# A change to a kernel

A Trainium2 kernel in raw Bass. Each change is traced through the code before it is run; then its result is given, and at the end why.

## The inputs

From the reference program:

~~~python
D_MODEL = 1024
BATCH = 1
SEQ = 512
DEPTH = 1
N_META = 16
BLOCK = 128
MLA_HEADS = 8
QK_NOPE = 64
QK_ROPE = 32
V_HEAD = 64
Q_LORA = 256
KV_LORA = 128
ROPE_THETA = 10000.0
MLA_WIDTH = MLA_HEADS * V_HEAD
CONV_CH = 512
CONV_K = 31
CONV_WIDTH = CONV_CH
MIX_WIDTH = MLA_WIDTH + CONV_WIDTH
IN_COLS = 2 * CONV_CH + Q_LORA + KV_LORA + QK_ROPE
N_KEYS = 128
N_EXPERTS = N_KEYS * N_KEYS
PEER_HEADS = 8
PEER_DK = 128
PEER_DK_HALF = PEER_DK // 2
PEER_TOPK = 16
PEER_CHUNK = 128
NORM_EPS = 1e-6
N_HEADS = 16
HEAD_DIM = 64
ATTN_WIDTH = N_HEADS * HEAD_DIM
KV_LATENT = 128
IDX_HEADS = 8
IDX_DIM = 64
TOPK_MAX = 256
Q_BLOCK = 128
RNN_WIDTH = 1024
RNN_BLOCKS = 16
RNN_BLOCK_DIM = RNN_WIDTH // RNN_BLOCKS
CONV_WIDTH_2 = 4
LRU_C = 8.0
SPLITS = (ATTN_WIDTH, KV_LATENT, IDX_HEADS * IDX_DIM, IDX_DIM, IDX_HEADS, ATTN_WIDTH, RNN_WIDTH, RNN_WIDTH, 2 * D_MODEL)
IN_WIDTH = sum(SPLITS)
_drawn_inputs = setup_inputs
def setup_inputs(seed=0):
    out = dict(first_inputs(seed))
    for name, value in second_inputs(seed + 1).items():
        if name != "x":
            out[name + "_2"] = value
    return out
def setup_inputs(seed=0):
    import zlib
    import numpy as np
    out = dict(_drawn_inputs(seed))
    spreads = {}
    factors = {'g_q': 3.404,
     'g_conv_ln': 2.803,
     'b_conv_ln': 3.157,
     'g_out_attn': 3.22,
     'g_out_conv': 3.092,
     'g_ffn_norm': 5.393,
     'norm_gain_2': 3.874,
     'b_merge_2': 28.15,
     'kv_norm_gain_2': 8.0,
     'idx_ln_gain_2': 5.772,
     'idx_ln_bias_2': 6.702,
     'conv_b_2': 7.345,
     'b_rg_a_2': 64.0,
     'b_rg_x_2': 64.0,
     'final_norm_gain_2': 31.141}
    for name, (base, spread) in spreads.items():
        noise = np.random.default_rng([zlib.crc32(name.encode()), seed]).standard_normal(out[name].shape)
        drawn = base * np.exp(spread * noise) if base else spread * noise
        out[name] = __import__('jax').numpy.asarray(drawn.astype(out[name].dtype))
    for name, factor in factors.items():
        out[name] = (out[name] * factor).astype(out[name].dtype)
    return out
~~~

## The kernel

This version passes the check below. Parts that the changes do not touch are left out, as marked.

~~~python
from contextlib import ExitStack
import numpy as np
import concourse.bass as bass
from concourse import mybir
F32 = mybir.dt.float32
F32R = mybir.dt.float32r
BF16 = mybir.dt.bfloat16
U32 = mybir.dt.uint32
ALU = mybir.AluOpType
ACT = mybir.ActivationFunctionType
AX = mybir.AxisListType
D = 1024
META = 16
S = 512
T = META + S
# ... lines 16 to 31 left out
SPILLED = 9
DENSE_AT = (0, 2, 4, 7, 9, 11, 14)
ORDER = []
for _n in range(N_GROUPS):
    _dense = sum(_n > _d for _d in DENSE_AT)
    ORDER.append(SPILLED + _dense if _n in DENSE_AT else _n - _dense)
FETCH = 128
REST = S - FETCH
BLOCKS = REST // 32
# ... lines 41 to 46 stand in the diff
SC = 1.0 / (96.0 ** 0.5)
W_IN, W_OUT, W_Q, W_SPILL, W_EXP = 0, 12, 20, 28, 28 + 8 * SPILLED
W_IDX = W_EXP + 8 * (N_GROUPS - SPILLED) + 8 * N_GROUPS
W_BRANCH = W_IDX + 6
W_RNN = W_BRANCH + 8 * 3
W_L2 = W_RNN + 8
N_TILES = W_L2 + 8 * 5
def expert_steps():
    for i in range(8):
# ... lines 56 to 84 left out
class Signal:
    def __init__(self, sem, step=1):
        self.sem, self.step = sem, step
        self.count, self.counts, self.planned = 0, {}, False
    def tell(self, *events):
        self.count += self.step
        for event in events:
            self.counts[event] = self.count
        return self.sem, self.step
    def at(self, *event):
        event = event[0] if len(event) == 1 else event
        return self.sem, self.counts[event] if self.planned else 1
class Plan:
    def step(self, *args, **kwargs):
        return self
    wait_ge = then_inc = dma_start = matmul = transpose = activation = copy = mul = sqrt = memset = step
    tensor_tensor = tensor_scalar = scalar_tensor_tensor = tensor_tensor_scan = tensor_reduce = step
    tensor_copy = reciprocal = max = max_index = match_replace = indirect_dma_start = step
def build_program(nc, hT, wstream, gains, consts, trig, w_uq, w_ukv, keys, w_uk, w_uv, w_rg, u_rows, v_rows, out):
# ... lines 104 to 107 left out
    def signal(name, step=1):
        s = Signal(ctx.enter_context(nc.semaphore(name)), step)
        signals.append(s)
        return s
    def sb(stack, name, shape, dt=F32):
        return stack.enter_context(nc.sbuf_tensor(name, shape, dt))
# ... lines 114 to 138 left out
    sq = [sb(ctx, f"sq{i}", [128, T]) for i in range(2)]
    tmps = tmp + sq
# ... lines 141 to 144 left out
    hx = [h[:, k, META:T] for k in range(KT)]
# ... lines 146 to 148 left out
    A = ExitStack()
    trg = sb(A, "trg", [128, T])
    uq = sb(A, "uq", [128, 2048])
    ukv = sb(A, "ukv", [128, 1024])
    cq = sb(A, "cq", [128, 3, T])
    cqn = sb(A, "cqn", [128, 3, T])
    kr = sb(A, "kr", [128, T])
    hc = sb(A, "hc", [128, 4, PADC + T])
    vt = sb(A, "vt", [128, 5, 512])
    kTh = [sb(A, f"kTh{i}", [128, T]) for i in range(2)]
    qTh = [sb(A, f"qTh{i}", [128, 512]) for i in range(2)]
    Pb = [sb(A, f"P{i}", [128, T]) for i in range(4)]
    PTb = [sb(A, f"PT{i}", [128, 640]) for i in range(3)]
# ... lines 162 to 168 stand in the diff
    kTh += [below_XH[:, 4, :], below_XH[:, 5, :]]
    qTh += [below_XH[:, 6, 0:512], below_XH[:, 7, 0:512]]
    A.close()
    P = ExitStack()
    fetched = [sb(P, f"fetched{i}", [128, D]) for i in range(NEARLY)]
    iota_psum = wide[1][:, 0:128]
    eidx = diag[:, 0, :].bitcast(U32)
    egate, eact, eweight = diag[:, 1, :], diag[:, 2, :], diag[:, 3, :]
    B = ExitStack()
# ... lines 178 to 203 left out
    hots.append((*(x[:, 0:512].rearrange("p (i c) -> p i c", i=4) for x in sq), None))
# ... lines 205 to 212 left out
    P.close()
# ... lines 214 to 252 left out
    eP = [sq[0][:, 0:512], sq[1][:, 0:512], eP[0][:, :], eP[1][:, :], rb[:, 0:512],
# ... lines 254 to 260 left out
    ld_gn, ld_cst, ld_trg, ld_uq, ld_ukv = (signal(f"ld_{x}", 16) for x in ("gn", "cst", "trg", "uq", "ukv"))
# ... lines 262 to 275 left out
    z_out, rope_step, latent_norm = signal("z_out"), signal("rope_step"), signal("latent_norm")
    gate_in, gate_sig, conv_in = signal("gate_in"), signal("gate_sig"), signal("conv_in")
    tap_dve, tap_mm, tap_w, conv_out = signal("tap_dve"), signal("tap_mm"), signal("tap_w"), signal("conv_out")
    v_mm, v_made = signal("v_mm"), signal("v_made")
    qk_mm, qk_act, qk_dve = signal("qk_mm"), signal("qk_act"), signal("qk_dve")
    scored, row_max, softened, recip, normed = (signal(x) for x in ("scored", "row_max", "softened", "recip", "normed"))
# ... lines 282 to 305 left out
    UNITS = [(2 * pair + p, qt) for pair in range(4)
# ... lines 307 to 311 left out
    RELUED = [tmp[1], tmp[2], sq[0], rb, tmp[0]]
# ... lines 313 to 334 left out
            return row % NEARLY, row - NEARLY if row >= NEARLY else None
        x = row - EARLY_PICKS
        return x % NFETCH, row - NEARLY if x < NEARLY else row - NFETCH if x >= NFETCH else None
    def conv_schedule():
        at, taps = {}, []
        def some(slot, n):
            for _ in range(min(n, len(taps))):
                at.setdefault(slot, []).append(taps.pop(0))
        for c in range(4):
# ... lines 344 to 357 stand in the diff
        tile = [0]
        bank_freed = {}
        def take(bank, *freed):
            for s, event in bank_freed.get(bank, ()):
                pe.wait_ge(*s.at(event))
            bank_freed[bank] = freed
        ring = [0]
        def next_bank(name, *freed):
            b = ring[0] % 4
            ring[0] += 1
            take(b, *freed)
# ... lines 369 to 381 left out
        def product(xh, xl, chunks, names, freed, x_ready=None):
# ... lines 383 to 387 left out
            for j, ((a, b), bank) in enumerate(zip(chunks, bs)):
                end = [("tile", n)] if j == len(chunks) - 1 else []
                passes(bank[:, 0:b - a], n % NSPLIT, xh, xl, a, b, x_ready if j == 0 else None, range(KT), 0,
                       names[j], *end)
        def ones_sums(src, n, bank, col, first, name, rows=128, last=False):
# ... lines 393 to 433 left out
        ones_sums(sq[0], T, wide[0], 0, False, "in", last=True)
        take("wide1", (rb_ready, "in"))
        broadcast("in", T, wide[1])
        product(XH, XL, *halves_of(("in", 2), (z_out, ("in", 2))))
        product(XH, XL, *halves_of(("in", 3), (z_out, ("in", 3))))
        pe.wait_ge(*squared.at("q", 0))
        pe.wait_ge(*mean.at("in", 1))
        ones_sums(acc0, T, wide[0], 0, True, ("q", "acc"))
        pe.wait_ge(*squared.at("q", 1))
        ones_sums(sq[1], T, wide[0], 0, False, "q", last=True)
        pe.wait_ge(*squared.at("kv", 0))
# ... lines 445 to 451 stand in the diff
            mm.then_inc(*qk_mm.tell(("q", hd)))
        def project_k(pair, half, bank=banks[2], key=2):
            a, b = CH[half]
            take(key, (qk_act, ("k", pair, half)))
            pe.matmul(bank[:, 0:b - a], ukv[:, pair * 128:pair * 128 + 128], cqn[:, 2, a:b], start=True,
                      stop=True).then_inc(*qk_mm.tell(("k", pair, half)))
        def scores(n):
            hd, qt = UNITS[n]
            cols, d0 = META + 128 * (qt + 1), META + 128 * qt
            wb, qb, kb = wide[n % 2], qTh[hd % 4], kTh[hd % 4]
            take(f"wide{n % 2}", (softened, n))
# ... lines 463 to 472 stand in the diff
                               skip_group_check=True)
            mm.then_inc(*scored.tell(n))
        def turn(n):
            qt = UNITS[n][1]
            P = Pb[n % 4]
            pe.wait_ge(*normed.at(n))
            take(0, (turned_out, n))
            pe.transpose(wide[0][0:META, 640:768], P[:, 0:META], ident)
            for i in range(qt + 1):
                mm = pe.transpose(banks[0][:, i * 128:i * 128 + 128], P[:, META + i * 128:META + i * 128 + 128], ident)
            mm.then_inc(*turned.tell(n))
        def values(*units):
            hd, qt = UNITS[units[0]]
            if qt == 0:
                take(3, (squared, ("oa", hd // 2)), (x_lo_dve, ("oa", hd // 2)))
# ... lines 488 to 490 left out
            for v, pt, o in two:
                pe.matmul(o, v[0:META, 0, :], pt[0:META, 512:640], start=True, stop=False, skip_group_check=True)
# ... lines 493 to 499 left out
        for c in range(4):
            product(XH, XL, *halves_of(("a", c), (gate_in, ("v", c))))
            if c == 0:
                take("wide1", (latent_norm, 1))
# ... lines 504 to 512 left out
            if c == 0:
                pe.wait_ge(*mean.at("kv", 1))
                take("wide0", (latent_norm, 2))
                broadcast("kv", T, wide[0])
            if c == 1:
                pe.wait_ge(*ld_uq.at("uq"))
                pe.wait_ge(*ld_ukv.at("ukv"))
                pe.wait_ge(*latent_norm.at(2))
                for i, (a, m) in enumerate([(0, META)] + [(META + 128 * i, 128) for i in range(4)]):
                    bank = next_bank(("v", i), (v_made, i))
                    pe.matmul(bank[0:m, :], cqn[:, 2, a:a + m], ukv[:, 512:1024], start=True, stop=True).then_inc(*v_mm.tell(i))
            if c == 2:
                project_k(0, 1, wide[1], "wide1")
                project_q(1, wide[0], "wide0")
# ... lines 527 to 552 stand in the diff
        for n in range(len(UNITS) + 4):
            if 1 < n < len(UNITS):
                scores(n)
            if n > 0:
                next(conv_mms, None)
            if 0 <= n - 3 < len(UNITS):
                turn(n - 3)
            if n < 24:
                pair, step = n // 8 + 1, n % 8
                if step in (0, 2):
                    project_q(2 * pair + step // 2)
                elif step in (4, 5):
                    project_k(pair, step - 4)
            if n == 5:
                pe.wait_ge(*v_made.at(4))
# ... lines 568 to 574 stand in the diff
            n = W_OUT + 4 * half + m // 2
            if m % 2 == 0:
                pe.wait_ge(*w_hi.at(n))
                pe.wait_ge(*w_lo.at(n))
            bank = next_bank(("out", half, m), (h_added, ("out", 1, m)) if half else (out_scaled, m))
            passes(bank[:, :], n % NSPLIT, XH, XL, 0, 512, x_ready, range(4 * half, 4 * half + 4),
                   4 * (m % 2 - half), ("out", half, m), *([("tile", n)] if m % 2 else []))
        def attention_ready(k):
            return (x_hi, ("oa", k)), (x_lo_dve, ("oa", k))
        def conv_ready(k):
            return (x_hi, ("oc", k - 4)), ((x_lo_pool, x_lo_dve)[k % 2], ("oc", k - 4))
        for m in range(8):
            half_out(0, m, attention_ready if m == 0 else None)
            if m == 0:
                pe.wait_ge(*softened.at(31))
                pe.wait_ge(*added.at("oa", 2))
# ... lines 591 to 605 stand in the diff
            half_out(1, m, conv_ready if m == 0 else None)
        tile[0] = W_Q
        def raw_ready(k):
            return (x_hi, ("raw", k)), (x_lo_dve, ("raw", k))
        for m in range(8):
            product(GH, GL, *full(("qp", m), (qp_made, m)), x_ready=raw_ready if m == 0 else None)
            if m == 0:
                pe.wait_ge(*rb_ready.at("oc"))
                pe.wait_ge(*added.at("ffn", 6))
                ones_sums(tmp[0], 512, wide[0], 0, True, ("ffn", "acc"))
                pe.wait_ge(*squared.at("ffn", 7))
                ones_sums(sq[0], 512, wide[0], 0, False, "ffn", last=True)
# ... lines 618 to 696 left out
        ones_sums(sq[0], 512, wide[0], 0, False, "fin", last=True)
        pe.wait_ge(*squared.at("fin2", 7))
        ones_sums(sq[1], 512, wide[0], 8, False, "fin2", last=True)
# ... lines 700 to 702 left out
        bank = next_bank("wx", (idx_out, ("wx",)))
# ... lines 704 to 708 left out
        bank = next_bank("mean", (idx_step, "centred"))
# ... lines 710 to 737 left out
        for pair in range(4):
# ... lines 739 to 773 left out
        for b in range(4):
            take(b)
# ... lines 776 to 787 left out
        def scores2(n):
            hd, qt = UNITS2[n]
            cols = 128 * (qt + 1)
# ... lines 791 to 794 left out
            pe.matmul(SB[n % 2][:, 0:cols], qlr_of(hd)[:, qt * 128:qt * 128 + 128], ckvT[:, 0:cols], start=True,
# ... lines 796 to 847 left out
        pe.wait_ge(*added.at("end", 6))
        ones_sums(tmp[0], 512, wide[0], 0, True, ("end", "acc"))
        pe.wait_ge(*squared.at("end", 7))
        ones_sums(sq[0], 512, wide[0], 0, False, "end", last=True)
        broadcast("end", 512, wide[1])
# ... lines 853 to 880 left out
    def scalar(act):
# ... lines 882 to 908 left out
        def square_in(k):
            if k > 2:
                act.wait_ge(*added.at("in", k - 2))
            square(acc0 if k == 0 else sq[(k - 1) % 2][:, :], h[:, k, :], "in", k)
# ... lines 913 to 929 left out
        act.mul(inv512[:, :], ones, 1.0 / 512.0).then_inc(*consts_made.tell("inv512"))
        act.mul(inv64[:, :], ones, 1.0 / 64.0).then_inc(*consts_made.tell("inv64"))
# ... lines 932 to 934 left out
        act.wait_ge(*sums.at("in", "acc"))
        square(acc0, cq[:, 0, :], "q", 0)
        act.wait_ge(*z_out.at(("in", 1, 1)))
        act.wait_ge(*added.at("in", 6))
        square(sq[1][:, :], cq[:, 1, :], "q", 1)
        roots("q", T)
        act.wait_ge(*z_out.at(("in", 2, 1)))
        act.wait_ge(*sums.at("in"))
        square(sq[0][:, :], cq[:, 2, :], "kv", 0)
# ... lines 944 to 956 stand in the diff
            if hd > 3:
                act.wait_ge(*scored.at(8 * (hd // 2) - 9))
            act.mul(qTh[hd % 4][0:64, :], bank[0:64, 0:512], SC).then_inc(*qk_act.tell(("q", hd)))
        def project_k(pair, half, bank):
            a, b = CH[half]
            act.wait_ge(*qk_mm.at("k", pair, half))
            if pair > 1:
                act.wait_ge(*scored.at(8 * pair - 9))
            act.copy(kTh[2 * pair % 4][0:64, a:b], bank[0:64, 0:b - a])
            act.copy(kTh[2 * pair % 4 + 1][0:64, a:b], bank[64:128, 0:b - a]).then_inc(*qk_act.tell(("k", pair, half)))
        def soften(n):
            cols = META + 128 * (UNITS[n][1] + 1)
            act.wait_ge(*row_max.at(n))
            if n > 3:
# ... lines 971 to 976 stand in the diff
            if n > 3:
                act.wait_ge(*valued.at(n - 4))
            act.copy(PTb[n % 4][0:META, 512:640], wide[0][0:META, 640:768])
            act.copy(PTb[n % 4][:, 0:cols], banks[0][:, 0:cols]).then_inc(*turned_out.tell(n))
        for c in range(4):
            stream()
            if c == 3:
                tap_weights(2)
# ... lines 985 to 993 left out
                project_k(0, 1, wide[1])
                project_q(1, wide[0])
            if c == 3:
                soften(0)
                soften(1)
            if c == 1:
                for i in range(5):
                    m = META if i == 0 else 128
# ... lines 1002 to 1022 stand in the diff
        act.wait_ge(*gemm.at("tile", W_OUT - 1))
        for n in range(len(UNITS) + 4):
            if 0 <= n - 3 < len(UNITS):
                turn(n - 3)
            if n < len(UNITS):
# ... lines 1028 to 1040 stand in the diff
                act.wait_ge(*valued.at(n - 4))
                scaled_hi(XH[:, pair, 0:512], banks[3][:, :], g("g_oa", pair), "oa", pair)
                if pair == 0:
                    act.wait_ge(*latent_norm.at(2))
                if pair > 1:
                    act.wait_ge(*added.at("oa", pair - 1))
                square(cq[:, 0 if pair == 0 else 2, 0:512], banks[3][:, :], "oa", pair)
            conv_norms(n)
        for c in range(4):
# ... lines 1050 to 1053 left out
        act.wait_ge(*conv_step.at("ln", 3))
# ... lines 1055 to 1062 left out
        for m in range(8):
            if m % 2 == 0:
                stream()
            if m > 0:
# ... lines 1067 to 1070 left out
                elif m > 3:
                    act.wait_ge(*added.at("ffn", m - 3))
                square((tmp[0] if m == 1 else sq[m % 2])[:, 0:512], hx[m - 1], "ffn", m - 1)
# ... lines 1074 to 1076 left out
        square(sq[0][:, 0:512], hx[7], "ffn", 7)
# ... lines 1078 to 1102 left out
        def scatter(t0):
            blk = t0 // 32
            def gate(q):
                act.wait_ge(*hot.at(q))
                for t in range(4 * q, 4 * q + 4):
                    act.mul(hots[q % 4][0][:, t % 4, :], hots[q % 4][0][:, t % 4, :],
# ... lines 1109 to 1141 left out
        def final_squares(m):
# ... lines 1143 to 1147 left out
            for name, i, scale in (("fin", 0, 1.0), ("fin2", 1, g("g_fin", m))):
                if m > 1:
                    act.wait_ge(*added.at(name, m - 1))
                square((sq if m else tmp)[i][:, 0:512], hx[m], name, m, scale)
# ... lines 1152 to 1217 left out
        for n, (j, qt) in enumerate(HEAD_PAIRS):
# ... lines 1219 to 1243 left out
        act.activation(sps[:, 3, :], sps[:, 2, :], ACT.Ln).then_inc(*lam_act.tell("ln"))
# ... lines 1245 to 1297 left out
        def latent_q(pair):
# ... lines 1299 to 1301 left out
            for p, bank in enumerate((halves[2], banks[3][:, :])):
                act.mul(qlr_of(2 * pair + p), bank, 0.125).then_inc(*lat_q.tell(2 * pair + p))
        latent_q(0)
        for n in range(len(UNITS2) + 7):
            if 0 <= n - 3 < len(UNITS2):
                cols = 128 * (UNITS2[n - 3][1] + 1)
# ... lines 1308 to 1310 left out
                act.copy(ePT[(n - 3) % 3][:, 0:cols],
                         halves[(n - 3) % 2][:, 0:cols]).then_inc(*lat_turned.tell(n - 3))
            if n < len(UNITS2):
                hd, qt = UNITS2[n]
                cols = 128 * (qt + 1)
                act.wait_ge(*lat_max.at(n))
                act.activation(eP[n % 6][:, 0:cols], eP[n % 6][:, 0:cols], ACT.Exp, bias=emx[n % 6][:, 0:1],
# ... lines 1318 to 1336 left out
        for m in range(8):
            stream()
            if m > 0:
                act.wait_ge(*h_added.at("out2", m - 1))
                if m > 3:
                    act.wait_ge(*added.at("end", m - 3))
                square((tmp[0] if m == 1 else sq[m % 2])[:, 0:512], hx[m - 1], "end", m - 1)
# ... lines 1344 to 1346 left out
        act.wait_ge(*added.at("end", 5))
        square(sq[0][:, 0:512], hx[7], "end", 7)
        roots("end", 512)
    def vector(dve):
        def statistic(name, n, bank, col, size, slot, after=None):
            for part, (p, a, b) in enumerate(parts_of(n)):
# ... lines 1353 to 1356 left out
                dve.tensor_scalar(st[0:p, 0, a:b], bank[0:p, col + a:col + b], 1.0 / size, EPS, ALU.mult,
                                  ALU.add).then_inc(*mean.tell((name, part)))
                dve.wait_ge(*root.at(name, part))
                dve.reciprocal(st[0:p, slot, a:b], st[0:p, 1, a:b]).then_inc(*inverse.tell((name, part)))
        def mean_of(name, bank, size, after):
            dve.wait_ge(*sums.at(name))
            dve.wait_ge(*spread.at(*after))
            dve.tensor_scalar(st[:, 0, 0:4], bank[:, 0:4], 1.0 / size, EPS, ALU.mult, ALU.add).then_inc(
                *mean.tell((name, 0)))
        def inverse_of(name, slot):
            dve.wait_ge(*root.at(name, 0))
            dve.reciprocal(st[:, slot, 0:4], st[:, 1, 0:4]).then_inc(*inverse.tell((name, 0)))
# ... lines 1369 to 1372 left out
        def diagonals(name, n, slot, after=None):
# ... lines 1374 to 1379 left out
        def add_square(acc, q, name, k):
            dve.wait_ge(*squared.at(name, k))
            if k > 1:
                dve.wait_ge(*added.at(name, k - 1))
            dve.tensor_tensor(acc, acc, q, ALU.add).then_inc(*added.tell((name, k)))
# ... lines 1385 to 1391 left out
        for k in range(KT):
# ... lines 1393 to 1395 left out
            elif k > 2:
                add_square(acc0, sq[(k - 3) % 2][:, :], "in", k - 2)
        add_square(acc0, sq[1][:, :], "in", 6)
# ... lines 1399 to 1401 left out
        def evict(i):
            for j, (a, b) in enumerate(CH):
# ... lines 1404 to 1406 left out
                dve.tensor_tensor(cq[:, i, a:b], bank_of["in", i, j][:, 0:b - a], rb[:, a:b],
# ... lines 1408 to 1411 left out
        dve.wait_ge(*ld_trg.at("trg"))
        for j, (a, b) in enumerate(CH):
            u, v = tmp[(2 + 2 * j) % 3], tmp[(3 + 2 * j) % 3]
            dve.wait_ge(*gemm.at("in", 3, j))
            dve.wait_ge(*(rope_step.at("kr", 0) if j else x_lo_dve.at("in", 7)))
            dve.tensor_tensor(v[64:128, a:b], bank_of["in", 3, j][64:128, 0:b - a], rb[64:128, a:b],
                              ALU.mult).then_inc(*z_out.tell(("in", 3, j)))
            dve.wait_ge(*z_out.at("in", 3, j))
            dve.tensor_tensor(kr[64:96, a:b], v[64:96, a:b], trg[64:96, a:b],
                              ALU.mult).then_inc(*rope_step.tell(("cos", j)))
# ... lines 1422 to 1427 stand in the diff
        statistic("kv", T, wide[0], 0, 128, 3)
        def taps(slot):
            for c, k in CONV_DVE.get(slot, ()):
                w = g("conv_w", c * 31 + k)
                x = hc[:, c, k:k + 512]
                if k == 0:
                    dve.wait_ge(*conv_in.at(c, 1))
                    dve.wait_ge(*pad_done.at("hc"))
# ... lines 1436 to 1463 stand in the diff
            if n > 5:
# ... lines 1465 to 1479 stand in the diff
                diagonals("q", T, 2, after="in")
                dve.wait_ge(*bcast.at("q"))
                for i in range(2):
                    dve.scalar_tensor_tensor(cqn[:, i, :], cq[:, i, :], g("g_q", i), wide[1][:, 0:T], ALU.mult,
                                             ALU.mult).then_inc(*latent_norm.tell(i))
            for j, (a, b) in enumerate(CH):
                dve.wait_ge(*gemm.at("a", c, j))
                if c > 0:
                    dve.wait_ge(*conv_in.at(c - 1, 1))
                dve.tensor_tensor(v[:, a:b], bank_of["a", c, j][:, 0:b - a], rb[:, a:b],
                                  ALU.mult).then_inc(*gate_in.tell(("v", c, j)))
            taps(("mid", c))
            if c == 0:
                diagonals("kv", T, 3, after="q")
                dve.wait_ge(*bcast.at("kv"))
                dve.scalar_tensor_tensor(cqn[:, 2, :], cq[:, 2, :], g("g_kv"), wide[0][:, 0:T], ALU.mult,
# ... lines 1496 to 1502 left out
                dve.tensor_tensor(hc[:, c, PADC + a:PADC + b], v[:, a:b], u[:, a:b],
                                  ALU.mult).then_inc(*conv_in.tell((c, j)))
            if c == 2:
                project_q(0, wide[0])
                copy_kr(0)
                project_q(1, wide[0])
                copy_kr(1)
            taps(("end", c))
# ... lines 1511 to 1533 stand in the diff
            if n < len(UNITS):
                hd, qt = UNITS[n]
                if n > 1:
                    soften(n)
                pair, step = n // 8 + 1, n % 8
                if pair < 4 and step in (0, 2):
# ... lines 1540 to 1549 stand in the diff
                scaled_lo(XL[:, pair, 0:512], banks[3][:, :], g("g_oa", pair), XH[:, pair, 0:512], pair, "oa")
                if pair in (1, 2):
                    add_square(cq[:, 0, 0:512], cq[:, 2, 0:512], "oa", pair)
            conv_norms(n)
        def evict_scaled(m):
            u = tmp[m % 3][:, 0:512]
            dve.wait_ge(*gemm.at("out", 0, m))
            if m == 0:
                dve.wait_ge(*rb_ready.at("oa"))
# ... lines 1559 to 1562 left out
            dve.tensor_tensor(hx[m], u, hx[m], ALU.add).then_inc(*h_added.tell(("out", 0, m)))
        for c in (1, 2):
            add_square(attn[:, 0, :], attn[:, c, :], "oc", c)
        mean_of("oa", wide[1], 512, ("kv", 4))
        inverse_of("oa", 3)
        diagonals("oa", 512, 3, after="ln")
        mean_of("oc", wide[0], 512, ("ln", 3))
# ... lines 1570 to 1583 left out
        for m in range(8):
            if m > 0:
                scaled_lo(GL[:, m - 1, :], hx[m - 1], g("g_ffn", m - 1), GH[:, m - 1, :], m - 1, "raw")
            if m > 1:
                add_square(tmp[0][:, 0:512], sq[m % 2][:, 0:512], "ffn", m - 1)
            dve.wait_ge(*gemm.at("out", 1, m))
            dve.wait_ge(*h_added.at("out", 0, m))
            dve.tensor_tensor(hx[m], bank_of["out", 1, m][:, :], hx[m], ALU.add).then_inc(*h_added.tell(("out", 1, m)))
# ... lines 1592 to 1609 left out
        dve.tensor_scalar(code[:, 0, :], iota[:, 0:16], 1.0, 128.0, ALU.add, ALU.mult).then_inc(*routed.tell("code 0"))
        dve.tensor_scalar(code[:, 1, :], iota[:, 0:16], 128.0, None, ALU.mult).then_inc(*routed.tell("code"))
        def route(tt):
# ... lines 1613 to 1645 left out
            dve.tensor_tensor(cand[:, :, 0:16], s4[:, :, 0, 0:1].to_broadcast([128, 8, 16]), s4[:, :, 1, :],
                              ALU.add).then_inc(*routed.tell((tt, "row 0")))
            dve.tensor_tensor(cand[:, :, 16:72].rearrange("p h (a b) -> p h a b", a=7),
                              s4[:, :, 0, 1:8].unsqueeze(3).to_broadcast([128, 8, 7, 8]),
                              s4[:, :, 1, 0:8].unsqueeze(2).to_broadcast([128, 8, 7, 8]),
                              ALU.add).then_inc(*routed.tell((tt, "rows 1 to 7")))
            dve.tensor_tensor(cand[:, :, 72:80], s4[:, :, 0, 8:16], s4[:, :, 1, 0:1].to_broadcast([128, 8, 8]),
                              ALU.add).then_inc(*routed.tell((tt, "pairs")))
# ... lines 1654 to 1685 left out
            dve.scalar_tensor_tensor(selu[:, 0, :], selq[:, 1, :], 128.0, selq[:, 2, :], ALU.max,
                                     ALU.add).then_inc(*routed.tell((tt, "code of a")))
# ... lines 1688 to 1692 left out
            dve.tensor_tensor(selu[:, 1, :], selq[:, 0, :], selq[:, 1, :],
                              ALU.add).then_inc(*routed.tell((tt, "chosen")))
# ... lines 1695 to 1717 left out
            dve.tensor_reduce(sm[:, 0, :], gates, AX.X, ALU.add).then_inc(*routed.tell((tt, "total")))
            dve.wait_ge(*routed.at(tt, "total"))
            dve.reciprocal(sm[:, 1, :], sm[:, 0, :]).then_inc(*routed.tell((tt, "share")))
            dve.wait_ge(*routed.at(tt, "share"))
            if tt == 0:
# ... lines 1723 to 1725 left out
                dve.scalar_tensor_tensor(eidx, ijg[:, 0, :], 128.0, ijg[:, 1, :], ALU.mult,
                                         ALU.add).then_inc(*routed.tell((0, "experts")))
# ... lines 1728 to 1753 left out
        def pick():
# ... lines 1755 to 1759 left out
            if what == "gate":
                dve.wait_ge(*row_gelu.at("all"))
                dve.tensor_tensor(eweight, eweight, egate, ALU.mult).then_inc(*picked.tell("weights"))
# ... lines 1763 to 1776 left out
            elif s == 0:
                dve.wait_ge(*picked.at("weights"))
                dve.tensor_scalar(wide[1][:, :], flat, eweight[:, 0:1], None,
                                  ALU.mult).then_inc(*picked.tell(("v", 0)))
            else:
                dve.wait_ge(*picked.at("v", s - 1))
                dve.scalar_tensor_tensor(wide[1][:, :], flat, eweight[:, s:s + 1], wide[1][:, :], ALU.mult,
                                         ALU.add).then_inc(*picked.tell(("v", s)))
# ... lines 1785 to 1792 left out
        for what, n, i in EXPERTS:
# ... lines 1794 to 1818 left out
            if n == N_GROUPS - 1 and i > 1:
                add_square(tmp[0][:, 0:512], sq[0][:, 0:512], "fin", i - 1)
                add_square(tmp[1][:, 0:512], sq[1][:, 0:512], "fin2", i - 1)
            dve.wait_ge(*gemm.at("V", n, i))
            dve.tensor_tensor(hx[i][:, FETCH:S], bank_of["V", n, i][:, 0:REST], hx[i][:, FETCH:S],
                              ALU.add).then_inc(*h_added.tell(("V", n, i)))
            picks_after()
            if (n, i) == (N_GROUPS - 2, 7):
                dve.wait_ge(*row_sum_mm.at("all"))
                first = h[:, :, META:META + FETCH]
                dve.tensor_tensor(first, wide[0][:, :].rearrange("p (k t) -> p k t", k=KT), first,
                                  ALU.add).then_inc(*h_added.tell("rows"))
        scaled_lo(FL[:, 7, :], hx[7], gg[:, 7:8], FH[:, 7, :], 7, "fresh")
        dve.wait_ge(*sums.at("fin2"))
        dve.tensor_scalar(st[:, 2, 0:4], wide[0][:, 0:4], 1.0 / D, EPS, ALU.mult,
                          ALU.add).then_inc(*mean.tell(("fin", 0)))
        dve.tensor_scalar(st[:, 0, 0:4], wide[0][:, 8:12], 1.0 / D, None, ALU.mult).then_inc(*mean.tell(("part", 0)))
        dve.wait_ge(*mean.at("part", 0))
        dve.scalar_tensor_tensor(st[:, 0, 0:4], st[:, 2, 0:4], EPS, st[:, 0, 0:4], ALU.mult,
                                 ALU.add).then_inc(*mean.tell(("fin2", 0)))
        dve.wait_ge(*root.at("fin2", 0))
        dve.reciprocal(st[:, 0, 0:4], st[:, 1, 0:4]).then_inc(*inverse.tell(("fin2", 0)))
# ... lines 1841 to 1843 left out
        dve.reciprocal(st[:, 2, 0:4], st[:, 2, 0:4]).then_inc(*inverse.tell(("fin", 0)))
# ... lines 1845 to 1888 left out
        dve.tensor_scalar(kx[0:64, :], kx[0:64, :], g("b_idx")[0:64, :], None, ALU.add).then_inc(*idx_step.tell("kxn"))
# ... lines 1890 to 1892 left out
        for n, (j, qt) in enumerate(HEAD_PAIRS):
# ... lines 1894 to 1905 left out
            else:
                dve.wait_ge(*summed.at(j - 1, qt))
                dve.scalar_tensor_tensor(so, u, wx[:, qt, j:j + 1], so, ALU.mult,
                                         ALU.add).then_inc(*summed.tell((j, qt)))
        for qt in range(1, 4):
            last = sidx[qt - 1][:, qt * 128:qt * 128 + 128]
            dve.wait_ge(*summed.at(7, qt))
            dve.tensor_tensor(last, last, cmask, ALU.add).then_inc(*summed.tell(("masked", qt)))
# ... lines 1914 to 1924 left out
        def branch_in(c):
# ... lines 1926 to 1930 left out
            dve.tensor_scalar(xc, xr[:, 0:512], g("conv_w2", c * 4), g("conv_b2", c), ALU.mult,
                              ALU.add).then_inc(*branch_conv.tell((c, 0)))
            for k in range(1, 4):
                dve.wait_ge(*branch_conv.at(c, k - 1))
                dve.scalar_tensor_tensor(xc, xr[:, k:k + 512], g("conv_w2", c * 4 + k), xc, ALU.mult,
                                         ALU.add).then_inc(*branch_conv.tell((c, k)))
# ... lines 1937 to 1942 left out
        dve.tensor_scalar(s_(2), s_(1), 1.0, None, ALU.add).then_inc(*lam_step.tell("one_more"))
        dve.wait_ge(*lam_step.at("one_more"))
        dve.tensor_scalar(s_(4), s_(2), -1.0, None, ALU.add).then_inc(*lam_step.tell("rounded"))
# ... lines 1946 to 1948 left out
        dve.tensor_tensor(s_(4), s_(4), s_(5), ALU.add).then_inc(*lam_step.tell("divisor"))
        dve.wait_ge(*lam_step.at("divisor"))
        dve.reciprocal(s_(4), s_(4)).then_inc(*lam_step.tell("inverse"))
        dve.wait_ge(*lam_act.at("ln"))
        dve.wait_ge(*lam_step.at("inverse"))
        dve.tensor_tensor(s_(3), s_(3), s_(5), ALU.add).then_inc(*lam_step.tell("log"))
# ... lines 1955 to 1959 left out
        dve.tensor_tensor(s_(4), s_(4), s_(0), ALU.add).then_inc(*lam_step.tell("softplus"))
# ... lines 1961 to 1963 left out
        for c in range(8):
# ... lines 1965 to 1975 left out
            dve.scalar_tensor_tensor(y, y, 1.0, b3, ALU.add, ALU.mult).then_inc(*branch_step.tell((c, "y")))
# ... lines 1977 to 1979 left out
            dve.tensor_tensor_scan(b3, b2, y, 0.0, ALU.mult, ALU.add).then_inc(*branch_step.tell((c, "scan")))
# ... lines 1981 to 1993 left out
        for qt in range(1, 4):
            so, do = sidx[qt - 1], dt_[qt - 1]
            dve.wait_ge(*topped.at("left", 15, qt - 1))
            dve.tensor_scalar(so[:, :], so[:, :], TAKEN, -1.0, ALU.is_equal,
                              ALU.add).then_inc(*masked.tell(("out", qt)))
            dve.wait_ge(*masked.at("out", qt))
            dve.scalar_tensor_tensor(do[:, :], so[:, :], BIG, dist[:, 384 - 128 * qt:512], ALU.mult,
                                     ALU.add).then_inc(*masked.tell(qt))
        dve.wait_ge(*masked.at(3))
        for n in range(len(UNITS2) + 7):
            if n < len(UNITS2):
                hd, qt = UNITS2[n]
                slope = float(np.exp2(np.float32(-8.0 * (hd + 1) / 16)))
                cols = 128 * (qt + 1)
                P, m = eP[n % 6][:, 0:cols], emx[n % 6]
# ... lines 2009 to 2011 left out
                dve.scalar_tensor_tensor(P, dist[:, 384:512] if qt == 0 else dt_[qt - 1][:, :], slope,
                                         banks[n % 2][:, 0:cols], ALU.mult, ALU.add).then_inc(*lat_p.tell(n))
                dve.wait_ge(*lat_p.at(n))
                dve.tensor_reduce(m[:, 0:1], P, AX.X, ALU.max, negate=True).then_inc(*lat_max.tell(n))
            if 0 <= n - 1 < len(UNITS2):
                cols = 128 * (UNITS2[n - 1][1] + 1)
                P, m = eP[(n - 1) % 6][:, 0:cols], emx[(n - 1) % 6]
                dve.wait_ge(*lat_soft.at(n - 1))
                dve.reciprocal(m[:, 2:3], m[:, 1:2]).then_inc(*lat_recip.tell(n - 1))
                dve.wait_ge(*lat_recip.at(n - 1))
                dve.tensor_scalar(P, P, m[:, 2:3], None, ALU.mult).then_inc(*lat_norm.tell(n - 1))
# ... lines 2023 to 2030 left out
        for m in range(8):
# ... lines 2032 to 2039 left out
            dve.tensor_tensor(mixed[:, m, :], u, mixed[:, m, :], ALU.add).then_inc(*mixed_step.tell(("mix", m)))
# ... lines 2041 to 2044 left out
        for m in range(8):
            if m > 1:
                add_square(tmp[0][:, 0:512], sq[m % 2][:, 0:512], "end", m - 1)
            dve.wait_ge(*gemm.at("out2", m))
            dve.tensor_tensor(hx[m], bank_of["out2", m][:, :], hx[m], ALU.add).then_inc(*h_added.tell(("out2", m)))
        statistic("end", 512, wide[0], 0, D, 2, after=("ckv", 3))
        diagonals("end", 512, 2, after="ckv")
        dve.wait_ge(*bcast.at("end"))
# ... lines 2053 to 2157 left out
    def sync(sp):
# ... lines 2159 to 2180 left out
        sp.dma_start(trg[:, :], trig).then_inc(*ld_trg.tell("trg"))
# ... lines 2182 to 2282 left out
def layouts(a):
# ... lines 2284 to 2332 left out
    cols = []
    for name, n in GAINS:
        if name == "conv_w":
            cols.append(a["conv_w"][0].reshape(31, 4, 128).transpose(2, 1, 0).reshape(128, 124))
        elif name == "conv_w2":
            cols.append(a["conv_w_2"][0].reshape(4, 8, 128).transpose(2, 1, 0).reshape(128, 32))
        else:
            cols.append(_cols(gv[name]))
    c, t = _constants()
    return {
        "hT": hT, "wstream": wstream, "gains": np.concatenate(cols, 1), "consts": c, "trig": t, "w_uq": uq,
        "u_rows": a["peer_u"][0], "v_rows": a["peer_v"][0], "w_ukv": ukv, "keys": keys, "w_uk": uk, "w_uv": uv, "w_rg": rg,
    }
def kernel(**inputs):
# ... lines 2347 to 2351 left out
    args = {k: nc.dram_tensor(f"in_{k}", v.shape, F32, kind="ExternalInput").ap() for k, v in arrays.items()}
# ... lines 2353 to 2357 left out
~~~

## The check

Each version is built for the chip and then run in the instruction-level simulator with its race detector on. The run must end, and the outputs must be finite and agree with the reference within bounds. A version can fail by a data race, a semaphore race, a deadlock, NaN or inf, wrong values, a read of memory that it has not written, or a refusal by the build. The simulator fills memory that was never written with NaN and refuses most reads of bytes that still belong to an earlier tile.

## Change 1, to the kernel above

~~~diff
--- before.py
+++ after.py
@@ -41,6 +41,7 @@
 EARLY_PICKS, LEAD, NEARLY, NFETCH = 42, 4, 3, 6
 NCAND = 80
 NRAW, NSPLIT = 4, 3
+PE_TAPS = 21
 PADC = 14
 ND = 6
 CH = [(0, 264), (264, 528)]
@@ -162,7 +163,6 @@
     mx = [sb(A, f"mx{i}", [128, 4]) for i in range(6)]
     attn = sb(A, "attn", [128, 4, 512])
     co = sb(A, "co", [128, 4, 512])
-    pq = sb(A, "pq", [128, 2, 512])
     cd = [sb(A, f"cd{i}", [128, 128]) for i in range(ND)]
     acc0 = attn[:, :, :].rearrange("p i t -> p (i t)")[:, 0:T]
     PTb.append(attn[:, :, :].rearrange("p i t -> p (i t)")[:, 1024:1664])
@@ -344,14 +344,12 @@
             if c > 0:
                 some(("mid", c), 6 if c < 3 else 3)
             if c == 3:
-                some(("norm", 0, 0), 2)
-                some(("norm", 0, 1), 1)
-            if c < 3:
-                taps += [(c, k) for k in range(31)]
+                some(("unit", 0), 3)
+            taps += [(c, k) for k in range(31 if c < 3 else 0)]
             some(("end", c), 4 if c < 3 else 0)
+        taps += [(3, k) for k in range(PE_TAPS, 31)]
         for n in range(1, len(UNITS)):
-            some(("norm", n, 0), 2)
-            some(("norm", n, 1), 1)
+            some(("unit", n), 4 if n % 4 == 1 else 3)
         return at
     CONV_DVE = conv_schedule()
     def tensor(pe):
@@ -445,7 +443,7 @@
         pe.wait_ge(*mean.at("q", 1))
         ones_sums(sq[0], T, wide[0], 0, True, "kv", last=True)
         def project_q(hd, bank=banks[2], key=2):
-            take(key, (qk_act, ("q", hd)), (qk_dve, ("qv", hd)))
+            take(key, (qk_act, ("q", hd)), (qk_dve, ("q", hd)))
             for k in range(2):
                 mm = pe.matmul(bank[:, 0:512], uq[:, hd * 256 + k * 128:hd * 256 + k * 128 + 128], cqn[:, k, META:T],
                                start=k == 0, stop=k == 1)
@@ -463,10 +461,10 @@
             if qt == 0:
                 pe.wait_ge(*qk_act.at("q", hd))
                 pe.wait_ge(*qk_dve.at("q", hd))
-                pe.wait_ge(*qk_dve.at("kr", hd))
+                pe.wait_ge(*qk_dve.at("kr", hd % 4))
                 pe.wait_ge(*qk_act.at("k", hd // 2, 1))
             for a, b in [(0, min(cols, 512))] + ([(512, cols)] if cols > 512 else []):
-                pe.matmul(wb[:, a:b], qb[0:96, qt * 128:qt * 128 + 128], kb[0:96, a:b], start=True, stop=False,
+                pe.matmul(wb[:, a:b], qb[:, qt * 128:qt * 128 + 128], kb[:, a:b], start=True, stop=False,
                           skip_group_check=True)
                 da, db = max(a, d0), min(b, cols)
                 mm = pe.matmul(wb[:, da:db], identb[:, :], cmaskb[:, da - d0:db - d0], start=False, stop=True,
@@ -527,26 +525,25 @@
         def conv_taps():
             take(1, (conv_out, 3))
             pe.wait_ge(*conv_in.at(3, 1))
-            for k in range(31):
+            for k in range(PE_TAPS):
                 pe.wait_ge(*tap_w.at(k))
                 pe.matmul(banks[1][:, :], cd[k % ND][:, :], hc[:, 3, k:k + 512], start=k == 0,
-                          stop=k == 30).then_inc(*tap_mm.tell(k))
+                          stop=k == PE_TAPS - 1).then_inc(*tap_mm.tell(k))
                 yield
         def conv_norms(n):
-            if n == 23:
+            if n == 25:
                 pe.wait_ge(*tap_dve.at("end"))
-                pe.wait_ge(*conv_out.at(3))
                 take(1, (rb_ready, "ln"))
                 for c in range(4):
                     mm = pe.matmul(banks[1][:, :], inv512[:, :], co[:, c, :], start=c == 0, stop=c == 3)
                 mm.then_inc(*conv_mean.tell("mean"))
-            if n == 28:
+            if n == 30:
                 pe.wait_ge(*conv_step.at("centred", 3))
                 pe.wait_ge(*added.at("ln", 2))
                 ones_sums(cq[:, 1, :], 512, banks[1], 0, True, ("ln", "acc"))
                 pe.wait_ge(*squared.at("ln", 3))
                 ones_sums(sq[0], 512, banks[1], 0, False, "ln", last=True)
-            if n == 31:
+            if n == 33:
                 pe.wait_ge(*mean.at("ln", 0))
                 broadcast("ln", 512, banks[1])
         conv_mms = conv_taps()
@@ -568,7 +565,7 @@
             for step, units in VALUED.items():
                 if n >= step and (n - step) % 8 == 0 and n - step < 32:
                     values(*(n - step + u for u in units))
-            if n < 16:
+            if n % 3 == 2 and n < 16:
                 next(conv_mms, None)
             conv_norms(n)
         def half_out(half, m, x_ready):
@@ -591,15 +588,16 @@
                 ones_sums(cq[:, 0, :], 512, wide[1], 0, True, ("oa", "acc"))
                 pe.wait_ge(*squared.at("oa", 3))
                 ones_sums(cq[:, 2, :], 512, wide[1], 0, False, "oa", last=True)
+            if m == 2:
                 pe.wait_ge(*turned_out.at(31))
                 pe.wait_ge(*added.at("oc", 2))
                 ones_sums(attn[:, 0, :], 512, wide[0], 0, True, ("oc", "acc"))
                 pe.wait_ge(*squared.at("oc", 3))
                 ones_sums(attn[:, 3, :], 512, wide[0], 0, False, "oc", last=True)
-            if m == 2:
+            if m == 3:
                 pe.wait_ge(*mean.at("oa", 0))
                 broadcast("oa", 512, wide[1])
-            if m == 4:
+            if m == 5:
                 pe.wait_ge(*mean.at("oc", 0))
                 broadcast("oc", 512, wide[0])
         for m in range(8):
@@ -944,13 +942,13 @@
         roots("kv", T)
         weights = [0]
         def tap_weights(n):
-            for k in range(weights[0], min(weights[0] + n, 31)):
+            for k in range(weights[0], min(weights[0] + n, PE_TAPS)):
                 if k >= ND:
                     act.wait_ge(*tap_mm.at(k - ND))
                 act.mul(cd[k % ND][:, :], ident, g("conv_w", 3 * 31 + k)).then_inc(*tap_w.tell(k))
                 weights[0] += 1
         def conv_evict():
-            act.wait_ge(*tap_mm.at(30))
+            act.wait_ge(*tap_mm.at(PE_TAPS - 1))
             act.activation(co[:, 3, :], banks[1][:, :], ACT.Identity, bias=g("conv_b", 3)).then_inc(*conv_out.tell(3))
         def project_q(hd, bank):
             act.wait_ge(*qk_mm.at("q", hd))
@@ -971,6 +969,10 @@
                 act.wait_ge(*turned.at(n - 4))
             act.activation(Pb[n % 4][:, 0:cols], wide[n % 2][:, 0:cols], ACT.Exp, bias=mx[n % 6][:, 0:1],
                            accum_out=mx[n % 6][:, 1:2]).then_inc(*softened.tell(n))
+        def normalize(n):
+            cols = META + 128 * (UNITS[n][1] + 1)
+            act.wait_ge(*recip.at(n))
+            act.mul(Pb[n % 4][:, 0:cols], Pb[n % 4][:, 0:cols], mx[n % 6][:, 2:3]).then_inc(*normed.tell(n))
         def turn(n):
             cols = 128 * (UNITS[n][1] + 1)
             act.wait_ge(*turned.at(n))
@@ -1002,21 +1004,21 @@
                     act.wait_ge(*v_mm.at(i))
                     act.copy(vt[0:m, i, :], bank_of["v", i][0:m, :]).then_inc(*v_made.tell(i))
         def conv_norms(n):
-            if n == 24:
+            if n == 26:
                 act.wait_ge(*latent_norm.at(2))
-            if n in (24, 25, 26):
-                for c in ((0, 1), (2,), (3,))[n - 24]:
+            if n in (26, 27, 28):
+                for c in ((0, 1), (2,), (3,))[n - 26]:
                     act.wait_ge(*conv_step.at("centred", c))
                     if c == 3:
                         act.wait_ge(*added.at("ln", 1))
                     square((sq[(c - 1) % 2] if c else cq[:, 1, :])[:, 0:512], co[:, c, :], "ln", c)
-            if n == 28:
+            if n == 30:
                 roots("ln", 512)
-            if n == 31:
+            if n == 33:
                 act.wait_ge(*gate_in.at(("u", 3, 1)))
                 to_rb("ln", 512, banks[1])
-            if n in (33, 34):
-                for c in ((0, 1), (2, 3))[n - 33]:
+            if n == 35:
+                for c in range(4):
                     act.wait_ge(*conv_step.at("ln", c))
                     act.activation(co[:, c, :], co[:, c, :], ACT.Silu, bias=g("b_ln", c)).then_inc(*conv_silu.tell(c))
         stream()
@@ -1028,13 +1030,17 @@
                 hd, qt = UNITS[n]
                 if n > 1:
                     soften(n)
+                if n > 0:
+                    normalize(n - 1)
                 pair, step = n // 8 + 1, n % 8
                 if pair < 4 and step in (0, 2):
                     project_q(2 * pair + step // 2, banks[2])
                 elif pair < 4 and step in (4, 5):
                     project_k(pair, step - 4, banks[2])
-            tap_weights(2)
-            if n == 16:
+            if n == len(UNITS):
+                normalize(n - 1)
+            tap_weights(2 if n % 3 == 1 else 1)
+            if n == 18:
                 conv_evict()
             if n - 4 in (7, 15, 23, 31):
                 pair = (n - 4) // 8
@@ -1422,6 +1428,8 @@
             dve.tensor_tensor(u[64:96, a:b], v[96:128, a:b], trg[96:128, a:b],
                               ALU.mult).then_inc(*rope_step.tell(("sin", j)))
             dve.wait_ge(*rope_step.at("sin", j))
+            dve.tensor_tensor(kr[96:128, a:b], kr[64:96, a:b], u[64:96, a:b],
+                              ALU.add).then_inc(*rope_step.tell(("twin", j)))
             dve.tensor_tensor(kr[64:96, a:b], kr[64:96, a:b], u[64:96, a:b],
                               ALU.add).then_inc(*rope_step.tell(("kr", j)))
         statistic("q", T, wide[0], 0, 256, 2, after=("in", 4))
@@ -1436,28 +1444,19 @@
                     dve.tensor_scalar(co[:, c, :], x, w, g("conv_b", c), ALU.mult,
                                       ALU.add).then_inc(*tap_dve.tell((c, 0)))
                     continue
-                dve.wait_ge(*tap_dve.at(c, k - 1))
+                dve.wait_ge(*(conv_out.at(3) if (c, k) == (3, PE_TAPS) else tap_dve.at(c, k - 1)))
                 dve.scalar_tensor_tensor(co[:, c, :], x, w, co[:, c, :], ALU.mult, ALU.add).then_inc(
-                    *tap_dve.tell((c, k), *(["end"] if (c, k) == (2, 30) else [])))
+                    *tap_dve.tell((c, k), *(["end"] if (c, k) == (3, 30) else [])))
         def project_q(hd, bank):
-            u, v, qb = pq[64:96, 0, :], pq[64:96, 1, :], qTh[hd % 4]
             dve.wait_ge(*qk_mm.at("q", hd))
             if hd > 3:
                 dve.wait_ge(*scored.at(8 * (hd // 2) - 9))
-            if hd > 0:
-                dve.wait_ge(*qk_dve.at("q", hd - 1))
-            dve.scalar_tensor_tensor(u, bank[64:96, 0:512], SC, trg[64:96, META:T], ALU.mult,
-                                     ALU.mult).then_inc(*qk_dve.tell(("qu", hd)))
-            dve.scalar_tensor_tensor(v, bank[96:128, 0:512], SC, trg[96:128, META:T], ALU.mult,
-                                     ALU.mult).then_inc(*qk_dve.tell(("qv", hd)))
-            dve.wait_ge(*qk_dve.at("qv", hd))
-            dve.tensor_tensor(qb[64:96, :], u, v, ALU.add).then_inc(*qk_dve.tell(("q", hd)))
+            dve.scalar_tensor_tensor(qTh[hd % 4][64:128, :], bank[64:128, 0:512], SC, trg[64:128, META:T], ALU.mult,
+                                     ALU.mult).then_inc(*qk_dve.tell(("q", hd)))
         def copy_kr(hd):
             if hd == 0:
                 dve.wait_ge(*rope_step.at("kr", 1))
-            if hd > 3:
-                dve.wait_ge(*scored.at(8 * (hd // 2) - 9))
-            dve.tensor_copy(kTh[hd % 4][64:96, :], kr[64:96, :]).then_inc(*qk_dve.tell(("kr", hd)))
+            dve.tensor_copy(kTh[hd][64:128, :], kr[64:128, :]).then_inc(*qk_dve.tell(("kr", hd)))
         def soften(n):
             cols = META + 128 * (UNITS[n][1] + 1)
             dve.wait_ge(*scored.at(n))
@@ -1465,15 +1464,10 @@
                 dve.wait_ge(*normed.at(n - 6))
             dve.tensor_reduce(mx[n % 6][:, 0:1], wide[n % 2][:, 0:cols], AX.X, ALU.max,
                               negate=True).then_inc(*row_max.tell(n))
-        def normalize(n):
-            cols = META + 128 * (UNITS[n][1] + 1)
-            P, m = Pb[n % 4], mx[n % 6]
-            taps(("norm", n, 0))
+        def inverse_sum(n):
             dve.wait_ge(*softened.at(n))
-            dve.reciprocal(m[:, 2:3], m[:, 1:2]).then_inc(*recip.tell(n))
-            taps(("norm", n, 1))
-            dve.wait_ge(*recip.at(n))
-            dve.tensor_scalar(P[:, 0:cols], P[:, 0:cols], m[:, 2:3], None, ALU.mult).then_inc(*normed.tell(n))
+            dve.reciprocal(mx[n % 6][:, 2:3], mx[n % 6][:, 1:2]).then_inc(*recip.tell(n))
+            taps(("unit", n))
         for c in range(4):
             v, u = tmp[(2 * c) % 3], tmp[(2 * c + 1) % 3]
             if c == 0:
@@ -1511,23 +1505,23 @@
             if c == 3:
                 soften(0)
                 soften(1)
-                normalize(0)
+                inverse_sum(0)
         def conv_norms(n):
-            if n in (23, 24):
+            if n in (25, 26):
                 dve.wait_ge(*conv_mean.at("mean"))
-                for c in ((0, 1), (2, 3))[n - 23]:
+                for c in ((0, 1), (2, 3))[n - 25]:
                     dve.tensor_tensor(co[:, c, :], co[:, c, :], banks[1][:, :],
                                       ALU.subtract).then_inc(*conv_step.tell(("centred", c)))
-            if n in (25, 26):
-                add_square(cq[:, 1, 0:512], sq[n - 25][:, 0:512], "ln", n - 24)
-            if n == 28:
+            if n in (27, 28):
+                add_square(cq[:, 1, 0:512], sq[n - 27][:, 0:512], "ln", n - 26)
+            if n == 30:
                 mean_of("ln", banks[1], 512, ("q", 4))
-            if n == 29:
+            if n == 31:
                 inverse_of("ln", 2)
                 diagonals("ln", 512, 2, after="kv")
-            if n in (32, 33):
+            if n in (33, 34):
                 dve.wait_ge(*rb_ready.at("ln"))
-                for c in ((0, 1), (2, 3))[n - 32]:
+                for c in ((0, 1), (2, 3))[n - 33]:
                     dve.scalar_tensor_tensor(co[:, c, :], co[:, c, :], g("g_ln", c), rb[:, 0:512], ALU.mult,
                                              ALU.mult).then_inc(*conv_step.tell(("ln", c)))
         for n in range(len(UNITS) + 4):
@@ -1540,10 +1534,10 @@
                     if n == 0:
                         dve.wait_ge(*gemm.at("tile", W_OUT - 1))
                     project_q(2 * pair + step // 2, banks[2])
-                elif pair < 4 and step in (4, 5):
-                    copy_kr(2 * pair + step - 4)
+                elif pair == 1 and step in (4, 5):
+                    copy_kr(step - 2)
             if 1 < n <= len(UNITS):
-                normalize(n - 1)
+                inverse_sum(n - 1)
             if n - 4 in (7, 15, 23, 31):
                 pair = (n - 4) // 8
                 dve.wait_ge(*squared.at("oa", pair))
~~~

### Trace

1. Hunks in order:
 - `PE_TAPS = 21` is added and `pq` is removed (4 KiB of stack A).
 - `conv_schedule` uses `("unit", n)` slots and adds taps (3,21..30).
 - PE `project_q` frees bank 2 on `("q", hd)`, and `scores` contracts 128 rows and waits `("kr", hd % 4)`.
 - `conv_taps` has 21 taps, `conv_norms` moves to n = 25/30/33, and the extra tap is issued when `n % 3 == 2`.
 - `half_out` puts the oc sums at m=2, the oa broadcast at m=3 and the oc broadcast at m=5.
 - On ACT, weights and eviction stop at 21, `normalize` arrives, and the norms move to 26..28/30/33/35.
 - On DVE there is a `twin` write to `kr[96:128]`, a one-instruction `project_q`, four `copy_kr` calls, `inverse_sum`, and shifted norms.

2. Score arithmetic. Before, q rows 64:96 held cos part + sin part and met `kr` once. Now `qTh[hd % 4][64:128]` holds the cos part in 64:96 and the sin part in 96:128, and `kr[96:128]` is a copy of the roped `kr`. The product u·kr + v·kr equals (u+v)·kr, and SC still multiplies both halves. The values agree up to rounding.

3. Are rows 96:128 all written before PE reads them? `project_q` writes q rows 64:128 and ACT writes 0:64. `copy_kr` writes rows 64:128 of kTh 0 and 1 in the preamble (c=2). At n=4 and n=5, `copy_kr(step - 2)` writes 2 and 3. Later pairs rewrite only rows 0:64 of kTh through ACT, so rows 64:128 persist; head 4 reads buffer 0 and waits `("kr", 0)`. kTh 2 and 3 alias `below_XH`; DVE passed `gemm.at("tile", W_OUT - 1)` at n=0 before touching them. No row is left unwritten.

4. Reuse of qTh: `if hd > 3: dve.wait_ge(*scored.at(8 * (hd // 2) - 9))` gives scored(7) for heads 4 and 5, and scored(15) for 6 and 7. Units 0..7 belong to the pair that used the same buffers. The removed `("q", hd - 1)` wait protected `pq`, which no longer exists. Bank 2 is freed by both the ACT reader and the single DVE reader.

5. The twin write: `kr[96:128]` is formed from `kr[64:96]` and `u[64:96]`, after `rope_step.at("sin", j)`. Both SBUF inputs start at partition 64, so the Trainium skill's quadrant-hang condition on VectorE does not apply. The next instruction overwrites `kr[64:96]` in place with no wait. Could it clobber the twin's input? The Trainium skill makes VectorE a strict FIFO whose unheld next op may start early; its measured hazard is reading after writing. Here an earlier read precedes a later write, the instructions stream equal-sized patterns in order, and the later one cannot overtake. `copy_kr(0)` waits `("kr", 1)`, the last count, issued after both twins. In `project_q` one input is PSUM and the other SBUF, both starting at 64: legal.

6. PE tap count. `next` runs for n=1..16 (16 calls) and again at n=2,5,8,11,14 (5), giving 21; tap 20 falls at n=16. Weights on ACT: 2 visible at c=3, then one per n, two at n%3==1: n=0→3, 1→5, 2→6, 3→7, 4→9, 7→13, 10→17, 13→21. PE needs 3 by n=2, 7 by n=5, 11 by n=8, 19 by n=14, 21 by n=16; each is ready from an ACT trip at least two earlier. The reverse wait `tap_mm.at(k - ND)`: at ACT n=13 it needs tap 14, issued at PE n=11. There is no cycle. `conv_evict` at n=18 needs tap 20, from PE n=16.

7. DVE taps: up to `("unit", 0)` the slots take 4+6+4+6+4+3+3 = 30 of 93, leaving 63, plus 10 gives 73. Units 1..16 take 52, then 4,3,3 reach 62 at unit 19. Unit 20 takes (2,30), (3,21), (3,22); unit 21 four, unit 22 three, and unit 23 finishes with (3,30). Correcting the placement: `inverse_sum(23)` runs at DVE n=24. Tap (3,21), at DVE n=21, waits `conv_out.at(3)` from ACT n=18; this also covers `hc`, because PE waited `conv_in.at(3, 1)`. The bias enters once, in `conv_evict`.

8. Norm chain: PE n=25 waits `tap_dve` "end", from DVE n=24, and `take(1)` carries `(conv_out, 3)` in place of the removed line. DVE centres at 25 and 26; ACT squares at 26, 27, 28 into cq1, sq0, sq1, sq0. The add of sq0 at DVE n=27 precedes the square of c=3, which waits `added("ln", 1)`. Sums come at PE 30, mean at DVE 30, roots at ACT 30, inverse at DVE 31, broadcast at PE 33, `to_rb` at ACT 33, scaling at DVE 33 and 34, Silu at ACT 35. The loop's last trip is 35, so nothing is dropped.

9. `normalize` on ACT: at n it handles n-1, waiting `recip(n-1)`, which DVE issues at n after `softened(n-1)`. That wait also orders ACT's own Exp write and `accum_out` before the read. Unit 0 gets its reciprocal in the preamble and its `mul` at n=1; unit 31 gets both at n=32. PE `turn(n - 3)` needs `normed(n-3)` from ACT n-2. DVE `soften(n)` waits `normed(n-6)`, so `mx[n % 6]` is free of both ACT reads, and `accum_out` of a later unit follows the `recip` wait. The pointer-scale `mul` has the same form as the `cd` one.

10. Does ACT n wait on something behind it? `turn(n-3)` needs PE n, and PE n needs only ACT up to n-1 for bank 0. DVE's `project_q` before `inverse_sum` needs PE n. The graph advances.

11. `half_out`: m=0..3 use the four ring banks, so no `out_scaled` wait precedes the oa broadcast at m=3. `half_out(0, 4)` then waits `out_scaled` 0, which follows `rb_ready("oa")`. The oc sums at m=2 come before DVE's printed `mean_of("oc")`. The oc broadcast at m=5 now follows `out_scaled` 1; DVE lines 1570 to 1583 are left out, so its order against the evictions is not visible. On the printed lines nothing closes a cycle.

12. Removing `pq` moves `cd` by 4 KiB and shrinks A. Later tenants of that space are left out.

13. Weighing: no printed line yields a fault. The riskiest new access is rows 64:128 of the shared kTh buffers, closed by `pe.wait_ge(*qk_dve.at("kr", hd % 4))`. Residual doubts are the twin's in-place neighbour and the hidden DVE order around the oc broadcast. The forecast is a pass.

Verdict before the run: it passes the check (chance of passing: 80 in 100).

### Result

The version passed the check. It also gave the right result on a Trainium2 chip.

## Why change 1 passed

A near version deadlocked:

~~~text
DeadlockException: Deadlock detected!
simulate(): machine quiescent with 28 timeline(s) still parked — deadlock:
  core 0 I-13521: parked on SemWait { wait: SyncWait { sync_type: semaphore, id: 166, ant_name: Some("qk_mm"), wait_mode: sem_ge_imm, wait_value: Some(10), wait_reg: None }, receive_overhead_ns: 11 }
  core 0 I-18311: parked on SemWait { wait: SyncWait { sync_type: semaphore, id: 161, ant_name: Some("tap_mm"), wait_mode: sem_ge_imm, wait_value: Some(14), wait_reg: None }, receive_overhead_ns: 8 }
[cut]
~~~

From that version to this one:

~~~diff
--- before.py
+++ after.py
@@ -1040,5 +1040,5 @@
             if n == len(UNITS):
                 normalize(n - 1)
-            tap_weights(2)
+            tap_weights(2 if n % 3 == 1 else 1)
             if n == 18:
                 conv_evict()
~~~

The place most likely to break is the pacing of convolution taps against their weights. The rule comes from the code: only six `cd` buffers exist (`ND = 6`), so `act.wait_ge(*tap_mm.at(k - ND))` lets ACT run only six weights ahead of PE.

PE now issues one tap per trip from n=1, plus one when `n % 3 == 2 and n < 16`: 13 taps after n=10, 15 after n=11. With `tap_weights(2 if n % 3 == 1 else 1)`, ACT's last weight k=20, at n=13, needs tap 14, issued at PE n=11. ACT looks back.

With `tap_weights(2)`, ACT reaches k=19 at n=8 and needs tap 13, `tap_mm` value 14 as in the message. PE issues it only at n=11. At n=10 PE's `turn(7)` first needs `turned_out` 6, which ACT copies at n=9. That closes the cycle. The `qk_mm` wait for 10 fits head 5's projection, which PE issues after that turn; the parked reader is likely DVE's `project_q(5)`, though the message does not name the engine.

The earlier kernel could keep a flat 2 because its `if n < 16` gave PE its first tap at n=0 and a second tap in every trip from n=1 to n=15.

The trace in hindsight. The forecast was right. Step 6 decided it, with step 10's dependency order: its weight counts (3, 5, 6, 7, 9, 13, 17, 21), its tap totals and the lookback "at ACT n=13 it needs tap 14, issued at PE n=11" all recount correctly. 

Step 11 rested on left-out DVE lines; the pass settles that their order closes no cycle with the later oc broadcast. Step 5 left the in-place neighbour of the twin to streaming order. The Trainium skill's model of held VectorE instructions answers it better: the output start moves from partition 96 to 64, another quadrant, so the second add starts only after the first has finished. The right result on the chip agrees. Step 12's later tenants also built and ran.

To carry over. When taps or similar work are re-paced between a producer and a consumer sharing a small buffer ring, count both per trip: check that the producer's free-buffer wait never needs a consumer trip that itself waits on a later producer trip.
